# PE warm-up matmuls in the start-up phase: fewer of them, and one group placed later

A Trainium2 kernel in Tile, reviewed for correctness before it was run.

## The reference

~~~python
import jax, jax.numpy as jnp
from jax import lax
import numpy as np
D_MODEL = 1024
BATCH = 1
SEQ = 1024
DEPTH = 1
DEC_BATCH = 8
DEC_SEQ = 1
PAST_LEN = 8192
PAGE_SIZE = 128
META = 16
CHUNK = 64
CONV_W = 4
M_HEADS = 4
M_DK = 128
M_DV = 256
G_HEADS = 8
G_DK = 128
G_DV = 128
M_QK = M_HEADS * M_DK
M_V = M_HEADS * M_DV
G_QK = G_HEADS * G_DK
G_V = G_HEADS * G_DV
D_MIX = M_V + G_V
CONV_CH = 2 * G_QK + G_V
IN_SIZES = (M_QK, M_QK, M_V, M_V, M_V, M_HEADS, M_HEADS, G_QK, G_QK, G_V, G_V, G_HEADS, G_HEADS)
IN_COLS = sum(IN_SIZES)
IN_SPLITS = tuple(int(s) for s in np.cumsum(IN_SIZES)[:-1])
EPS = 1e-6
kernel_name = "hymba_mlstm_gdn_decoder_step"
def _rms_norm(x, w):
    xf = x.astype(jnp.float32)
    y = xf * lax.rsqrt(jnp.mean(xf * xf, axis=-1, keepdims=True) + EPS) * w.astype(jnp.float32)
    return y.astype(x.dtype)
def _head_rms(h):
    return h * lax.rsqrt(jnp.mean(h * h, axis=-1, keepdims=True) + EPS)
def _l2norm(x):
    return x * lax.rsqrt(jnp.sum(x * x, axis=-1, keepdims=True) + EPS)
def _causal_conv(buf, x, w):
    t = x.shape[1]
    xx = jnp.concatenate([buf.astype(x.dtype), x], axis=1)
    y = xx[:, 0:t] * w[0]
    for j in range(1, CONV_W):
        y = y + xx[:, j:j + t] * w[j]
    return y, xx[:, -(CONV_W - 1):]
def _mlstm_chunk(carry, inp):
    C, n, m = carry
    q, k, v, li, lf = inp
    L = q.shape[1]
    li = jnp.swapaxes(li, 1, 2)
    lf = jnp.swapaxes(lf, 1, 2)
    b = jnp.cumsum(lf, axis=-1)
    causal = jnp.tril(jnp.ones((L, L), dtype=bool))
    logw = jnp.where(causal, b[..., :, None] - b[..., None, :] + li[..., None, :], -jnp.inf)
    g = b + m[..., None]
    m_t = jnp.maximum(g, jnp.max(logw, axis=-1))
    w_prev = jnp.exp(g - m_t)
    p = jnp.exp(logw - m_t[..., None]) * jnp.einsum("bthd,bshd->bhts", q, k)
    num = w_prev[..., None] * jnp.einsum("bthd,bhde->bhte", q, C) + jnp.einsum("bhts,bshe->bhte", p, v)
    den = w_prev * jnp.einsum("bthd,bhd->bht", q, n) + jnp.sum(p, axis=-1)
    h = num / jnp.maximum(jnp.abs(den), jnp.exp(-m_t))[..., None]
    a = b[..., -1:] - b + li
    g_end = b[..., -1] + m
    m_new = jnp.maximum(g_end, jnp.max(a, axis=-1))
    ws = jnp.exp(a - m_new[..., None])
    dec = jnp.exp(g_end - m_new)
    C_new = dec[..., None, None] * C + jnp.einsum("bhs,bshd,bshe->bhde", ws, k, v)
    n_new = dec[..., None] * n + jnp.einsum("bhs,bshd->bhd", ws, k)
    return (C_new, n_new, m_new), jnp.swapaxes(h, 1, 2)
def _gdn_chunk(S, inp):
    q, k, v, beta, g = inp
    L = q.shape[1]
    gc = jnp.cumsum(jnp.swapaxes(g, 1, 2), axis=-1)
    bt = jnp.swapaxes(beta, 1, 2)
    incl = jnp.tril(jnp.ones((L, L), dtype=bool))
    strict = jnp.tril(jnp.ones((L, L), dtype=bool), -1)
    gamma = jnp.where(incl, jnp.exp(jnp.where(incl, gc[..., :, None] - gc[..., None, :], 0.0)), 0.0)
    kk = jnp.einsum("bthd,bshd->bhts", k, k)
    tmat = jnp.eye(L, dtype=q.dtype) + jnp.where(strict, bt[..., :, None] * kk * gamma, 0.0)
    rhs = jnp.concatenate([jnp.einsum("bht,bthe->bhte", bt, v),
                           jnp.einsum("bht,bthd->bhtd", bt * jnp.exp(gc), k)], axis=-1)
    sol = lax.linalg.triangular_solve(tmat, rhs, left_side=True, lower=True, unit_diagonal=True)
    dv = v.shape[-1]
    u, w = sol[..., :dv], sol[..., dv:]
    v_new = u - jnp.einsum("bhtd,bhde->bhte", w, S)
    qk = jnp.einsum("bthd,bshd->bhts", q, k) * gamma
    o = jnp.exp(gc)[..., None] * jnp.einsum("bthd,bhde->bhte", q, S) + jnp.einsum("bhts,bhse->bhte", qk, v_new)
    g_end = gc[..., -1]
    S_new = jnp.exp(g_end)[..., None, None] * S + jnp.einsum("bhs,bshd,bhse->bhde",
                                                             jnp.exp(g_end[..., None] - gc), k, v_new)
    return S_new, jnp.swapaxes(o, 1, 2)
def _chunked(step, carry, xs, first_len):
    bsz, t = xs[0].shape[:2]
    carry, y_head = step(carry, tuple(a[:, :first_len] for a in xs))
    rest = t - first_len
    if rest == 0:
        return carry, y_head
    nc = rest // CHUNK
    xs_rest = tuple(jnp.swapaxes(a[:, first_len:].reshape((bsz, nc, CHUNK) + a.shape[2:]), 0, 1) for a in xs)
    carry, ys = lax.scan(step, carry, xs_rest)
    ys = jnp.swapaxes(ys, 0, 1).reshape((bsz, rest) + ys.shape[3:])
    return carry, jnp.concatenate([y_head, ys], axis=1)
def _layer(x, state, first_len, norm_w, w_in, b_ig, b_fg, w_mnorm, conv_w, a_log, dt_bias, w_gnorm, w_out):
    f32 = jnp.float32
    C, n, m, S, conv_buf = state
    bsz, t, _ = x.shape
    u = _rms_norm(x, norm_w) @ w_in
    (q_m, k_m, v_m, o_m, z_m, i_m, f_m, q_g, k_g, v_g, z_g, b_g, a_g) = jnp.split(u, IN_SPLITS, axis=-1)
    qm = q_m.astype(f32).reshape(bsz, t, M_HEADS, M_DK)
    km = k_m.astype(f32).reshape(bsz, t, M_HEADS, M_DK) * (M_DK ** -0.5)
    vm = v_m.astype(f32).reshape(bsz, t, M_HEADS, M_DV)
    li = i_m.astype(f32) + b_ig.astype(f32)
    lf = jax.nn.log_sigmoid(f_m.astype(f32) + b_fg.astype(f32))
    (C, n, m), hm = _chunked(_mlstm_chunk, (C.astype(f32), n.astype(f32), m.astype(f32)),
                             (qm, km, vm, li, lf), first_len)
    ym = (_head_rms(hm).reshape(bsz, t, M_V) * w_mnorm.astype(f32)
          * jax.nn.sigmoid(o_m.astype(f32)) * jax.nn.silu(z_m.astype(f32)))
    qkv, conv_buf = _causal_conv(conv_buf, jnp.concatenate([q_g, k_g, v_g], axis=-1), conv_w)
    qkv = jax.nn.silu(qkv.astype(f32))
    qg, kg, vg = jnp.split(qkv, (G_QK, 2 * G_QK), axis=-1)
    qg = _l2norm(qg.reshape(bsz, t, G_HEADS, G_DK)) * (G_DK ** -0.5)
    kg = _l2norm(kg.reshape(bsz, t, G_HEADS, G_DK))
    vg = vg.reshape(bsz, t, G_HEADS, G_DV)
    beta = jax.nn.sigmoid(b_g.astype(f32))
    g = -jnp.exp(a_log.astype(f32)) * jax.nn.softplus(a_g.astype(f32) + dt_bias.astype(f32))
    S, og = _chunked(_gdn_chunk, S.astype(f32), (qg, kg, vg, beta, g), first_len)
    yg = (_head_rms(og) * w_gnorm.astype(f32)).reshape(bsz, t, G_V) * jax.nn.silu(z_g.astype(f32))
    y = jnp.concatenate([ym, yg], axis=-1).astype(x.dtype) @ w_out
    return x + y, (C, n, m, S, conv_buf)
def setup_inputs(seed: int = 0) -> dict:
    key = jax.random.key(seed)
    ks = jax.random.split(key, 20)
    nrm = jax.random.normal
    dt = jnp.exp(jax.random.uniform(ks[17], (DEPTH, G_HEADS), minval=np.log(1e-3), maxval=np.log(1e-1)))
    return {
        "x_prompt": nrm(ks[0], (BATCH, SEQ, D_MODEL), jnp.float32),
        "x_sample": nrm(ks[1], (DEC_BATCH, DEC_SEQ, D_MODEL), jnp.float32),
        "state_mlstm_C": 0.1 * nrm(ks[2], (DEPTH, DEC_BATCH, M_HEADS, M_DK, M_DV), jnp.float32),
        "state_mlstm_n": 0.5 * nrm(ks[3], (DEPTH, DEC_BATCH, M_HEADS, M_DK), jnp.float32),
        "state_mlstm_m": 0.5 * nrm(ks[4], (DEPTH, DEC_BATCH, M_HEADS), jnp.float32),
        "state_gdn_S": 0.1 * nrm(ks[5], (DEPTH, DEC_BATCH, G_HEADS, G_DK, G_DV), jnp.float32),
        "state_gdn_conv": nrm(ks[6], (DEPTH, DEC_BATCH, CONV_W - 1, CONV_CH), jnp.float32),
        "meta_tokens": nrm(ks[7], (META, D_MODEL), jnp.float32),
        "norm_w": 1.0 + 0.05 * nrm(ks[8], (DEPTH, D_MODEL), jnp.float32),
        "w_in": nrm(ks[9], (DEPTH, D_MODEL, IN_COLS), jnp.float32) * D_MODEL ** -0.5,
        "b_igate": -2.0 + 0.1 * nrm(ks[10], (DEPTH, M_HEADS), jnp.float32),
        "b_fgate": 3.0 + 0.5 * nrm(ks[11], (DEPTH, M_HEADS), jnp.float32),
        "w_mlstm_norm": 1.0 + 0.05 * nrm(ks[12], (DEPTH, M_V), jnp.float32),
        "conv_w": nrm(ks[13], (DEPTH, CONV_W, CONV_CH), jnp.float32) * CONV_W ** -0.5,
        "a_log": jnp.log(jax.random.uniform(ks[14], (DEPTH, G_HEADS), minval=1.0, maxval=16.0)),
        "dt_bias": dt + jnp.log(-jnp.expm1(-dt)),
        "w_gdn_norm": 1.0 + 0.05 * nrm(ks[15], (DEPTH, G_DV), jnp.float32),
        "w_out": nrm(ks[16], (DEPTH, D_MIX, D_MODEL), jnp.float32) * D_MIX ** -0.5,
        "final_norm_w": 1.0 + 0.05 * nrm(ks[18], (D_MODEL,), jnp.float32),
    }
def reference(x_prompt, x_sample, state_mlstm_C, state_mlstm_n, state_mlstm_m, state_gdn_S, state_gdn_conv,
              meta_tokens, norm_w, w_in, b_igate, b_fgate, w_mlstm_norm, conv_w, a_log, dt_bias,
              w_gdn_norm, w_out, final_norm_w):
    f32 = jnp.float32
    dtp = x_prompt.dtype
    bsz = x_prompt.shape[0]
    xp = jnp.concatenate([jnp.broadcast_to(meta_tokens.astype(dtp)[None], (bsz, META, D_MODEL)), x_prompt], axis=1)
    xs = x_sample
    n_new = x_sample.shape[1]
    new_p = []
    new_s = []
    for l in range(DEPTH):
        params = (norm_w[l], w_in[l], b_igate[l], b_fgate[l], w_mlstm_norm[l], conv_w[l],
                  a_log[l], dt_bias[l], w_gdn_norm[l], w_out[l])
        st_p = (jnp.zeros((bsz, M_HEADS, M_DK, M_DV), f32), jnp.zeros((bsz, M_HEADS, M_DK), f32),
                jnp.zeros((bsz, M_HEADS), f32), jnp.zeros((bsz, G_HEADS, G_DK, G_DV), f32),
                jnp.zeros((bsz, CONV_W - 1, CONV_CH), dtp))
        xp, sp = _layer(xp, st_p, META, *params)
        st_s = (state_mlstm_C[l], state_mlstm_n[l], state_mlstm_m[l], state_gdn_S[l], state_gdn_conv[l])
        xs, ss = _layer(xs, st_s, n_new, *params)
        new_p.append(sp)
        new_s.append(ss)
    y_prompt = _rms_norm(xp[:, META:], final_norm_w)
    y_sample = _rms_norm(xs, final_norm_w)
    dts = x_sample.dtype
    p_C = jnp.stack([s[0] for s in new_p]).astype(dtp)
    p_n = jnp.stack([s[1] for s in new_p]).astype(dtp)
    p_m = jnp.stack([s[2] for s in new_p]).astype(dtp)
    p_S = jnp.stack([s[3] for s in new_p]).astype(dtp)
    p_conv = jnp.stack([s[4] for s in new_p]).astype(dtp)
    s_C = jnp.stack([s[0] for s in new_s]).astype(dts)
    s_n = jnp.stack([s[1] for s in new_s]).astype(dts)
    s_m = jnp.stack([s[2] for s in new_s]).astype(dts)
    s_S = jnp.stack([s[3] for s in new_s]).astype(dts)
    s_conv = jnp.stack([s[4] for s in new_s]).astype(dts)
    return (y_prompt, y_sample, p_C, p_n, p_m, p_S, p_conv, s_C, s_n, s_m, s_S, s_conv)
_drawn_inputs = setup_inputs
def setup_inputs(seed=0):
    import zlib
    import numpy as np
    out = dict(_drawn_inputs(seed))
    spreads = {}
    factors = {'w_mlstm_norm': 5.292, 'w_gdn_norm': 2.735}
    for name, (base, spread) in spreads.items():
        noise = np.random.default_rng([zlib.crc32(name.encode()), seed]).standard_normal(out[name].shape)
        drawn = base * np.exp(spread * noise) if base else spread * noise
        out[name] = __import__('jax').numpy.asarray(drawn.astype(out[name].dtype))
    for name, factor in factors.items():
        out[name] = (out[name] * factor).astype(out[name].dtype)
    return out
~~~

## The kernel before

This version passed the check below.

Parts that the change does not touch are left out, as marked.

~~~python
from bisect import bisect_right
from contextlib import ExitStack
import numpy as np
import concourse.bacc as bacc
import concourse.bass as bass
import concourse.tile as tile
from concourse import mybir
from concourse._compat import with_exitstack
from concourse.bass_utils import run_bass_kernel_spmd
F32 = mybir.dt.float32
F32R = mybir.dt.float32r
I32 = mybir.dt.int32
AF = mybir.ActivationFunctionType
ALU = mybir.AluOpType
PSUM = bass.MemoryType.PSUM
DRAM = bass.MemoryType.DRAM
P = 128
D = 1024
KT = D // P
META = 16
SEQ = 1024
NS = 8
TP = META + SEQ
NT = TP + NS
MH, GH = 4, 8
NCH = 1 + SEQ // P
EPS = 1e-6
BIG = 1e30
MDK = 128.0
BLOCKS_ALL = [(0, 350), (350, 350), (700, 348)]
BLOCKS_Q = [(META - 4, 346), (META + 342, 346), (META + 688, 344)]
BLOCKS_FIRST = [(0, 272), (272, 256), (528, 256), (784, 264)]
BLOCKS_GATE = [(16, 344), (360, 344), (704, 344)]
QM, KM, VM, OM, ZM, IM, FM = 0, 512, 1024, 2048, 3072, 4096, 4100
QG, KG, VG, ZG, BG, AG = 4104, 5128, 6152, 7176, 8200, 8208
WSPLIT = [slice(0, 3), slice(3, 6), slice(6, 8)]
# ... lines 37 to 48 left out
class Plan:
    LAT, SLACK, DMA, POOL, QUEUED = 0.2, 1.0, 2.5, 1.0, 8
    SELF = dict(pe=0.0, dve=0.127, act=0.142, pool=0.102)
# ... lines 52 to 79 left out
        if op == "dma_start":
            load = getattr(out.tensor, "space", DRAM) != DRAM
            start = max([self.clock[eng], self.read.get(self.key(out), 0.0), self.dmas[-self.QUEUED]] + [self.done.get(self.key(x), (0.0, ""))[0] for x in ins])
            self.clock[eng] = start + 0.42
            self.clock["gen"] = max(self.clock["gen"], start) + 0.45
            size = 4 * int(np.prod(out.shape))
            run = min(4 * self.run_of(out), 4 * self.run_of(ins[0]))
            rate = 2.2e5 if ins[0].ap[0][0] == 0 else 3.6e5
            self.clock["dma"] = max(self.clock["dma"], self.clock["gen"] + 0.65) + max(size / rate, size / run * 2.5e-3 if load else 0.0)
            self.dmas.append(self.clock["dma"] + (0.9 if load else 0.45))
            self.done[self.key(out)] = self.dmas[-1], "dma"
            self.read[self.key(ins[0])] = max(self.read.get(self.key(ins[0]), 0.0), self.dmas[-1])
            return
        start = self.clock[eng]
        for x in ins:
            t, e = self.done.get(self.key(x), (0.0, eng))
            if e != eng:
                start = max(start, t + self.LAT)
            elif eng == "pool" or self.place.get(self.key(x)) == x.offset:
                start = max(start, t + self.SELF[eng])
        for x in (*ins, out):
            t, e = self.last.get(self.key(x), (0.0, eng))
            if e != eng:
                start = max(start, t + self.LAT)
        start = max(start, self.old.get(out.tensor.name, 0.0))
        if out.tensor.name in self.war:
            start = max(start, self.read.get(self.key(out), 0.0) + self.LAT)
        ptr = sum(free(x) == 1 for x in ins[1:])
        if eng == "pe":
            k, m = free(ins[1]), free(ins[0])
            if op == "transpose":
                cost = 0.11
            elif ins[0].dtype == F32R:
                cost = max(0.107, 0.417e-3 * k + 0.0145)
            elif m > 64 or m < 32:
                cost = 1.67e-3 * max(m, k)
            else:
                cost = max(1e-3 * m, 0.4e-3 * k if k > P else 0.0) + (0.0 if self.tiled else 0.32)
            self.tiled = op != "transpose" and 32 <= m <= 64
        elif eng == "dve":
            if op in ("transpose", "tensor_reduce"):
                n, cost = free(ins[0]), 1.55e-3
            else:
                cost = 1.04e-3 if len(ins) > ptr + (op[0] == "s") else 1.15e-3 if op == "memset" else 0.6e-3
            cost = 0.07 + n * cost + 0.06 * ptr
        elif eng == "act":
            cost = 0.05 + n * 0.83e-3 + 0.09 * ptr + (0.09 if extra is not None else 0.0)
        else:
            cost = 0.3 + 0.165 * n if power else 0.255 + n * 1.75e-3 if ins else 0.025 + n * 0.85e-3
        if eng == "pool":
            self.ports[0].append(start)
            self.ports[1].append(start + cost)
        elif eng == "dve" and self.shares(op, out, ins):
            i = bisect_right(self.ports[0], start) - 1
            if i >= 0:
                start = max(start, self.ports[1][i])
        self.clock[eng] = start + cost
        for x in ins:
            self.read[self.key(x)] = max(self.read.get(self.key(x), 0.0), start + cost)
        for x in (*ins, out):
            if self.key(x) in self.psum:
                self.last[self.key(x)] = start + cost, eng
        for x in (out, extra):
            if x is not None:
                self.done[self.key(x)] = start + cost, eng
                self.place[self.key(x)] = x.offset
    def shares(self, op, out, ins):
        if any(self.key(x) in self.psum for x in (*ins, out)):
            return False
        return sum(int(np.prod(x.shape[1:])) > 1 for x in ins) > 1 or op in ("tensor_copy", "tensor_scalar", "memset")
    def follow(self, t, old):
        self.read[t.tensor.name] = self.old[t.tensor.name] = self.read.get(old, 0.0) + self.LAT
    def when(self, x, wait):
        t, e = self.done.get(self.key(x), (0.0, ""))
        return t + (self.DMA if e == "dma" else wait + self.POOL * (e == "pool"))
    def take(self, tag, bufs, t):
        names, name = self.banks.setdefault(tag, [""] * bufs), self.key(t)
        self.psum.add(name)
        self.last[name] = self.last.get(names[-bufs], (0.0, ""))
        names.append(name)
    def room(self, tag, bufs):
        names = self.banks.get(tag)
        return self.last.get(names[-bufs], (0.0, ""))[0] + self.LAT if names else 0.0
    def add(self, gen, wait=0.45):
        self.threads.append([gen, 0.0, wait])
    def at(self, t):
        x = t[1]
        if callable(x):
            if not x():
                return None
            t[1] = x = 0.0
        return self.clock[x] - self.SLACK if isinstance(x, str) else x
    def step(self, t):
        try:
            x = next(t[0])
        except StopIteration:
            return False
        if isinstance(x, tuple):
            t[1] = self.done.get(self.key(x[0]), (0.0, ""))[0] + x[1]
        else:
            t[1] = 0.0 if x is None else x if callable(x) or isinstance(x, (str, float)) else self.when(x, t[2])
        return True
    @staticmethod
    def run_of(x):
        n = 1
        for stride, k in reversed(x.ap[1:]):
            if stride != n:
                break
            n *= k
        return n
    def run(self, filler):
        fill = [filler, 0.0, self.LAT]
        while fill or self.threads:
            now, first = self.clock["pe"], None
            for t in self.threads + ([fill] if fill else []):
                at = self.at(t)
                if at is not None and (first is None or at < first[0]):
                    first = at, t
                    if at <= now:
                        break
            assert first, "no thread can go on"
            at, t = first
            self.clock["pe"] = max(now, at)
            if not self.step(t):
                if t is fill:
                    fill = None
                else:
                    self.threads.remove(t)
class Ring:
    def __init__(self, plan, make, bufs):
        self.plan, self.make, self.idle, self.names = plan, make, list(range(bufs)), {}
    def can(self, k=1):
        return len(self.idle) >= k
    def get(self, *args):
        i = self.idle.pop(0)
        t = self.make(i, *args)
        self.old, self.names[i] = self.names.get(i), t.tensor.name
        self.plan.follow(t, self.old)
        return i, t
    def free(self, i):
        self.idle.append(i)
SCRATCH = 1024
GRAIN = 4
LOADW = 0.3
ISPLIT = (8, 10, 12)
RISE = (4, 6, 3)
MERGE = 0.5
SAMPLE = 1.5
ZS = (1, 2, 2, 1, 1, 1, 0, 0)
ORDERS = ((2, 3, 0, 1), (0, 1, 2, 3), (0, 1, 2, 3), (2, 3, 0, 1))
def weight_tiles():
    t = []
    for h in range(GH):
        t += [QG + P * h, KG + P * h, VG + P * h]
    for h in range(MH):
        t += [QM + P * h, KM + P * h, VM + 2 * P * h, VM + 2 * P * h + P]
    t += [ZG + P * h for h in range(GH)]
    for j in range(2 * MH):
        t += [OM + P * j, ZM + P * j]
    return t
def chunk(c):
    return (0, META) if c == 0 else (META + P * (c - 1), P)
@with_exitstack
def hymba_kernel(ctx: ExitStack, tc: tile.TileContext, a: dict, o: dict):
    nc = tc.nc
    plan = Plan()
    dve, act, pool, pe = (
        Engine(plan, n, e) for n, e in (("dve", nc.vector), ("act", nc.scalar), ("pool", nc.gpsimd), ("pe", nc.tensor)))
    sp = Engine(plan, "sp", nc.sync)
    ctx.enter_context(tc.manual_schedule())
    cp = ctx.enter_context(tc.tile_pool(name="cp", bufs=1))
    dr = ctx.enter_context(tc.tile_pool(name="dr", bufs=1, space=DRAM))
    ps = ctx.enter_context(tc.tile_pool(name="ps", bufs=4, space=PSUM))
    BANKS = dict(pj=2, s=4, k=2)
    def bank(tag, name):
        t = ps.tile([P, 512], F32, tag=tag, name=name, bufs=BANKS[tag])
        plan.take(tag, BANKS[tag], t)
        return t
    def room(tag):
        return plan.room(tag, BANKS[tag])
    def pst(name):
        return bank("s", name)
    def pst2(name):
        return bank("k", name)
    ident = cp.tile([P, P], F32, name="ident")
    cst = cp.tile([P, 3, P], F32, name="cst")
    triu, mneg, sel = (cst[:, i, :] for i in range(3))
    prm = cp.tile([P, 120], F32, name="prm")
    nw, wmn, wgn, gbias, cw = prm[:, 0:8], prm[:, 8:16], prm[:, 16:17], prm[:, 17:18], prm[:, 18:114]
    m16, neg16 = prm[:, 114:115], prm[:, 115:116]
    ones = cp.tile([P, P], F32, name="ones")
    mhalf = cp.tile([P, 8], F32, name="mhalf")
    pool.memset(mhalf, -0.5)
    phalf = cp.tile([P, NCH], F32, name="phalf")
    alog = cp.tile([P, GH], F32, name="alog")
    xp = ctx.enter_context(tc.tile_pool(name="xp", bufs=1))
    xht = xp.tile([P, 32 * 264], F32R, tag="xh", name="xht")
    xlt = xp.tile([P, 32 * 264], F32R, tag="xl", name="xlt")
    xh, xl = (t[:, 0 : KT * NT].rearrange("p (k t) -> p k t", k=KT) for t in (xht, xlt))
    wp = ctx.enter_context(tc.tile_pool(name="wp", bufs=2))
    wrs = []
    def load_w(src, name, wr=None):
        if wr is None:
            wr = wp.tile([P, KT, P], F32, tag="wr", name=f"wr{name}")
            plan.read[wr.tensor.name] = plan.read.get(wrs[-2], 0.0) if len(wrs) > 1 else 0.0
            wrs.append(wr.tensor.name)
        sp.dma_start(wr, src)
        hl = []
        def split(ks, part, eng=dve):
            if not hl:
                hl.extend(wp.tile([P, KT, P], F32R, tag=f"w{i}", name=f"w{i}{name}") for i in "hl")
            wh, wl = hl
            if part == 0:
                act.copy(wh[:, ks], wr[:, ks])
            else:
                eng.tensor_tensor(out=wl[:, ks], in0=wr[:, ks], in1=wh[:, ks].bitcast(F32), op=ALU.subtract)
        return hl, split, wr
    def product(pt, n, wh, wl, xs, start=True, stop=True, apart=False):
        kinds = [(wh, 0), (wh, 1)] + ([] if wl is None else [(wl, 0)])
        terms = [(kk, *kind) for kind in kinds for kk in range(KT)] if apart else [(kk, *kind) for kk in range(KT) for kind in kinds]
        for k, (kk, w_, i) in enumerate(terms):
            pe.matmul(pt[:, 0:n], w_[:, kk, :], xs(kk)[i], start=start and k == 0, stop=stop and k == len(terms) - 1)
            if k % GRAIN == GRAIN - 1:
                yield None
    def project(name, block, b, hl, evac, need=None, end=None, apart=False):
        (c0, n), (wh, wl) = block, hl
        ks = [i for i in range(NCH) if chunk(i)[0] < c0 + n and sum(chunk(i)) > c0]
        yield lambda: all(("xc", i) in done for i in ks)
        yield max(xdone[i] for i in ks)
        yield lambda: pjs[0] - pjs[1] < 2
        yield room("pj")
        pt = bank("pj", f"pj{name}_{b}")
        pjs[0] += 1
        yield from product(pt, n, wh, wl, lambda kk: (xh[:, kk, c0 : c0 + n], xl[:, kk, c0 : c0 + n]), apart=apart)
        evacq.append((need, lambda: evac(pt, c0, n), end))
        flush()
    pjs, evacq = [0, 0], []
    def ready():
        return bool(evacq) and (evacq[0][0] is None or evacq[0][0]())
    def flush():
        while ready():
            need, evac, end = evacq.pop(0)
            pjs[1] += 1
            evac()
            if end:
                end()
    def late_evacs():
        while not (("x",) in done and not evacq):
            yield lambda: ready() or ("x",) in done and not evacq
            flush()
    def project_all(jobs, hls):
        evacs = []
        for b, block in enumerate(jobs[0]["blocks"]):
            for i, it in enumerate(jobs):
                if b == 0:
                    yield has("split") if len(jobs) > 1 and i else None
                    if hls[i][1] is not None:
                        yield hls[i][len(jobs) == 1]
                    if it["cond"]:
                        yield it["cond"]
                    evacs.append(it["evac"]())
                last = b == len(it["blocks"]) - 1
                yield from project(it["name"], block, b, hls[i], evacs[i], it.get("need"), it["end"] if last else None, len(jobs) > 1 and b == 0)
    gp = ctx.enter_context(tc.tile_pool(name="gp", bufs=1))
    rows_d = dr.tile([2, 12 * NCH, P], F32, name="rows_d")
    sgate_d = dr.tile([NS, 28], F32, name="sgate_d")
    ngc = gp.tile([P, NCH, GH], F32, name="ngc")
    egc = gp.tile([P, NCH, GH], F32, name="egc")
    negc = gp.tile([P, NCH, GH], F32, name="negc")
    ews = gp.tile([P, NCH, GH], F32, name="ews")
    egend = gp.tile([P, NCH, GH], F32, name="egend")
    bq = gp.tile([P, NCH + 1, GH], F32, name="bq")
    cc = gp.tile([P, NCH, MH], F32, name="cc")
    mt = gp.tile([P, MH, NCH + 1], F32, name="mt")
    dec = gp.tile([P, NCH, MH], F32, name="dec")
    ws = gp.tile([P, NCH, MH], F32, name="ws")
    em = gp.tile([P, NCH, MH], F32, name="em")
    sgb = gp.tile([P, NS, 28], F32, name="sgb")
    wk = ctx.enter_context(tc.tile_pool(name="wk", bufs=2))
    ebuf = []
    for i in range(2):
        ebuf.append(gp.tile([P, 8, P], F32, name=f"ebuf{i}"))
    db = gp.tile([P, 8, P], F32, name="db")
    wa = gp.tile([P, 4, P], F32, name="wa")
    wb = gp.tile([P, 4, P], F32, name="wb")
    hst = gp.tile([P, GH + MH, 8], F32, name="hst")
    rsg = [(gp.tile([P, 1, 8], F32, name=f"rsm{h}"), 0) for h in range(MH)]
    rsg += [(gp.tile([P, GH, 8], F32, name="rsg"), h) for h in range(1)]
    rsg += [(rsg[MH][0], h) for h in range(1, GH)]
    rst = gp.tile([P, GH, 8], F32, name="rst")
    usam = gp.tile([P, 24, NS], F32, name="usam")
    pcv = gp.tile([P, 24, 3], F32, name="pcv")
    o_d = dr.tile([GH, P, 8, P], F32, name="o_d")
    h_d = dr.tile([2 * MH + GH, P, D], F32, name="h_d")
    hs = gp.tile([P, 16, NS], F32, name="hs")
    def w(tag, shape, name, bufs=2):
        t, names = wk.tile([P] + shape, F32, tag=tag, name=name, bufs=bufs), wnames.setdefault(tag, [""] * bufs)
        plan.follow(t, names[-bufs])
        names.append(t.tensor.name)
        return t
    wnames = {}
    small = gp.tile([P, 16, P], F32, name="small")
    plan.split(small, P)
    plan.war.add(small.tensor.name)
    PIECES, turns = dict(vt=(0, 2), wv=(2, 2), S=(4, 3), R=(7, 2), qs=(9, 2), oo=(11, 3)), {}
    def piece(tag):
        first, n = PIECES[tag]
        turns[tag] = k = turns.get(tag, -1) + 1
        return small[:, first + k % n, :]
    def ring(tag, bufs):
        tags = [f"{tag}{i}" for i in range(bufs)] + ["B", "E"]
        return Ring(plan, lambda i, shape, name, dt=F32: wk.tile([P] + shape, dt, tag=tags[i], name=name, bufs=1), bufs)
    r_cr = ring("cr", 6)
    r_kq, r_v, r_gm, r_N = ring("kq", 3), ring("v", 4), ring("gm", 3), ring("N", 2)
    done = set()
    def has(*key):
        return lambda: key in done
    junk0, xjunk = (e.rearrange("p a b -> p (a b)") for e in (ebuf[1], ebuf[0]))
    xs, xdone = [], {}
    for i, r in enumerate((r_N, r_kq, r_v, r_v, r_v, r_v, r_gm, r_gm, r_gm)):
        xs.append((r, *r.get([D], f"xt{i}")))
    warm = w("xss", [2], "warm", NCH + 1)
    nrow = wk.tile([1, D], F32, tag="E", name="nrow", bufs=1)
    wgr = wp.tile([P, KT, P], F32, tag="wr", name="wrg")
    wgh_ = wk.tile([P, KT, P], F32R, tag="B", name="whg", bufs=1)
    wrs.append(wgr.tensor.name)
    n0 = META + NS
    d0 = gp.tile([n0, n0], F32, name="d0")
    dve.memset(ones, 1.0)
    act.dma_start(nrow, a["norm_w"].unsqueeze(0))
    sp.dma_start(xs[1][2], a["x_p"][0:P, :])
    act.dma_start(xs[0][2][0:META], a["meta"])
    act.dma_start(xs[0][2][META:n0], a["x_s"])
    act.dma_start(ident, a["cst"][:, 0])
    sp.dma_start(xs[2][2], a["x_p"][P : 2 * P, :])
    act.activation(warm[:, 0:1], mhalf[:, 0:1], AF.Tanh)
    sp.dma_start(wgr, a["w_gate"])
    sp.dma_start(prm, a["prm"])
    wfirst = [load_w(a["wt"][1], "g0_1", db)]
    for i in (3, 4):
        sp.dma_start(xs[i][2], a["x_p"][P * (i - 1) : P * i, :])
    wfirst.append(load_w(a["wt"][2], "g0_2"))
    sp.dma_start(cst, a["cst"][:, 1:4])
    sp.dma_start(alog, a["a_log"].partition_broadcast(P))
    for i in range(5, NCH):
        sp.dma_start(xs[i][2], a["x_p"][P * (i - 1) : P * i, :])
    wgs = [t.rearrange("p k (g b c) -> p k g b c", g=4, b=2) for t in (wgh_, wgr)]
    nwb = [pst2(f"nwb{i}") for i in range(2)]
    def x_sum(i, eng):
        n, xt = n0 if i == 0 else P, xs[i][2]
        ss = w("xss", [2], f"xss{i}", NCH + 1)
        if eng is dve:
            dve.scalar_tensor_tensor(
                out=xjunk[0:n], in0=xt[0:n], scalar=1.0 / D, in1=xt[0:n], op0=ALU.mult, op1=ALU.mult, accum_out=ss[0:n, 0:1])
        else:
            act.activation(junk0[0:n], xt[0:n], AF.Square, scale=D ** -0.5, accum_out=ss[0:n, 0:1])
        pool.tensor_scalar(ss[0:n, 0:1], ss[0:n, 0:1], EPS, None, op0=ALU.add)
        pool.tensor_tensor(out=ss[0:n, 1:2], in0=ss[0:n, 0:1], in1=mhalf[0:n, 0:1], op=ALU.pow)
        return ss
    def x_norm(i, ss):
        xt = xs[i][2]
        ends = []
        for j in range(2):
            half = slice(512 * j, 512 * j + 512)
            dve.scalar_tensor_tensor(out=xt[:, half], in0=xt[:, half], scalar=ss[:, 1:2], in1=nwb[j], op0=ALU.mult, op1=ALU.mult)
            ends.append(plan.done[xt.tensor.name][0] + 0.3)
        return ends
    def x_turn(i, j):
        xt = xs[i][2]
        pt = pst(f"xtp{i}_{j}").rearrange("p (k t) -> p k t", k=4)
        for k in range(4):
            kk = 4 * j + k
            pe.transpose(pt[:, k, :], xt[:, P * kk : P * kk + P], ident)
        return pt
    def x_low(dst, src, eng=dve):
        eng.tensor_tensor(out=xl[dst], in0=src, in1=xh[dst].bitcast(F32), op=ALU.subtract)
        plan.done.pop(xl.tensor.name)
        plan.done.pop(xh.tensor.name, None)
    def place(i, j):
        return slice(None), slice(4 * j, 4 * j + 4), slice(chunk(i)[0], chunk(i)[0] + P)
    def turning(pt, n):
        for _ in range(n):
            pe.matmul(pt[:, 0:P], ones, ones, start=True, stop=True)
    def x_first():
        rise = pst("rise")
        turning(rise, RISE[0])
        for j in range(2):
            pe.matmul(nwb[j], ones[0:1, :], nrow[:, 512 * j : 512 * j + 512], start=True, stop=True)
        turning(rise, RISE[1])
        ss = {1: x_sum(1, act), 2: x_sum(2, act)}
        x_norm(1, ss[1])
        x0 = xs[0][2][0:n0]
        pt = {(1, j): x_turn(1, j) for j in range(2)}
        ss[0] = x_sum(0, dve)
        for j in range(2):
            act.copy(xh[place(1, j)], pt[1, j])
        p0 = pst("xtp0")[:, 0 : KT * n0].rearrange("p (k t) -> p k t", k=KT)
        for k in range(KT):
            pe.transpose(p0[:, k, :], x0[:, P * k : P * k + P], ident[0:n0, 0:n0])
        turning(rise, RISE[2])
        x_norm(2, ss[2])
        act.copy(wgs[0][:, :, :, 0], wgs[1][:, :, :, 0])
        act.activation(d0, ident[0:n0, 0:n0], AF.Copy, scale=ss[0][0:n0, 1:2])
        pool.tensor_tensor(out=wgs[0][:, :, :, 1], in0=wgs[1][:, :, :, 1], in1=wgs[0][:, :, :, 0].bitcast(F32), op=ALU.subtract)
        t0 = junk0[:, 0 : KT * n0].rearrange("p (k t) -> p k t", k=KT)
        dve.tensor_tensor(out=t0, in0=p0, in1=nw.unsqueeze(2).to_broadcast([P, KT, n0]), op=ALU.mult)
        pt[2, 0] = x_turn(2, 0)
        act.copy(xh[place(2, 0)], pt[2, 0])
        b0 = rise[:, P : P + n0]
        pe.matmul(b0, ones[0:n0, :], d0, start=True, stop=True)
        pt[2, 1] = x_turn(2, 1)
        dve.tensor_tensor(out=t0, in0=t0, in1=b0.unsqueeze(1).to_broadcast([P, KT, n0]), op=ALU.mult)
        act.copy(xh[place(2, 1)], pt[2, 1])
        parts = [((slice(None), slice(None), slice(d, d + s1 - s0)), t0[:, :, s0:s1]) for s0, s1, d in ((0, META, 0), (META, n0, TP))]
        for dst, src in parts:
            act.copy(xh[dst], src)
        ready = plan.clock["act"]
        for j in range(2):
            for i in (1, 2):
                x_low(place(i, j), pt[i, j])
        for dst, src in parts:
            x_low(dst, src, pool)
        for i in range(3):
            xdone[i] = ready
            xs[i][0].free(xs[i][1])
            done.add(("xc", i))
        first = [split for _, split, _ in wfirst]
        for part, eng in ((0, act), (1, dve)):
            for ks in WSPLIT:
                first[0](ks, part, eng)
        ss = {3: x_sum(3, act)}
        for ks in WSPLIT:
            first[1](ks, 0)
        for ks in WSPLIT[0:2]:
            first[1](ks, 1, pool)
        ss[4] = x_sum(4, act)
        first[1](WSPLIT[2], 1, pool)
        done.add(("split",))
        for i in (3, 4):
            plan.add(x_prep(i, x_norm(i, ss[i])))
        yield None
    def x_prep(i, ends=None):
        if not ends:
            yield has("xc", i - 2)
            yield xs[i][2], 0.3
            ss = x_sum(i, act)
            yield ss, 0.3
            ends = x_norm(i, ss)
        for j in range(2):
            yield ends[j]
            pt = x_turn(i, j)
            yield pt, 0.3
            act.copy(xh[place(i, j)], pt)
            x_low(place(i, j), pt)
        xdone[i] = plan.clock["dve"]
        done.add(("xc", i))
        xs[i][0].free(xs[i][1])
    def settings():
        pool.memset(phalf, 0.5)
        yield has("xc", 8)
        dve.tensor_scalar(wgh, wgn, 0.5, None, op0=ALU.mult)
        dve.tensor_scalar(wmq, wmn, 0.25, None, op0=ALU.mult)
        yield lambda: all(("xc", i) in done for i in range(NCH))
        for e in (ebuf[0], ebuf[1], db, wa, wb):
            pool.memset(e, 0.0)
            yield "pool"
        for e in vas:
            pool.memset(e[:, 256:257], 1.0)
        f0 = fold[:, 0:32]
        dve.tensor_tensor(out=f0, in0=ident[:, 0:32], in1=ident[:, 32:64], op=ALU.add)
        for i in (2, 3):
            dve.tensor_tensor(out=f0, in0=f0, in1=ident[:, 32 * i : 32 * i + 32], op=ALU.add)
        for i in (1, 2, 3):
            act.copy(fold[:, 32 * i : 32 * i + 32], f0)
    gr = wk.tile([P, NT], F32, tag="E", name="gr", bufs=1)
    gi, gbig = r_kq.get([2 * TP], "gb")
    goff = [0]
    def gtile(name, shape, n=P):
        size = int(np.prod(shape))
        ap = gbig[0:n, goff[0] : goff[0] + size]
        goff[0] += size
        if len(shape) == 2:
            ap = ap.rearrange("p (a b) -> p a b", a=shape[0])
        elif len(shape) == 3:
            ap = ap.rearrange("p (a b c) -> p a b c", a=shape[0], b=shape[1])
        return ap
    def evac_gate(pt, c0, n):
        act.activation(gr[:, c0 : c0 + n], pt[:, 0:n], AF.Identity, bias=gbias)
    gate_job = dict(src=a["w_gate"], name="g", blocks=BLOCKS_FIRST, cond=None, evac=lambda: evac_gate, end=lambda: done.add(("gr",)))
    def gates():
        G = gtile("G", [NCH + 1, 4, 8])
        dve.memset(G, 0.0)
        yield has("gr")
        yield gr
        toks = [(i,) + chunk(i) for i in range(NCH)] + [(NCH, TP, NS)]
        for grp in (toks[0:1], toks[1:5], toks[5:9], toks[9:10]):
            pt = pst(f"gtp{grp[0][0]}").rearrange("p (i c) -> p i c", i=4)
            n = grp[0][2]
            for j, (i, c0, n) in enumerate(grp):
                pe.transpose(pt[0:n, j, :], gr[:, c0 : c0 + n], ident)
            i0, m = grp[0][0], len(grp)
            yield pt
            p4 = pt[0:n, 0:m].rearrange("p i (g c) -> p i g c", g=4)
            act.copy(G[0:n, i0 : i0 + m], p4[:, :, :, 0:8])
            dve.tensor_tensor(out=G[0:n, i0 : i0 + m], in0=G[0:n, i0 : i0 + m], in1=p4[:, :, :, 16:24], op=ALU.add)
        NG = NCH + 1
        yield gbig
        dve.tensor_scalar(G[:, :, 1, :], G[:, :, 1, :], -1.0, None, op0=ALU.mult)
        X = G[:, :, 1::2, :]
        A2 = gtile("A2", [GH])
        act.activation(A2, alog, AF.Exp)
        e1 = gtile("e1", [NG, 2, 8])
        z = gtile("z", [NG, 2, 8])
        z2 = gtile("z2", [NG, 2, 8])
        pl = gtile("pl", [NG, 2, 8])
        tb = gtile("tb", [NG, GH])
        act.activation(tb, G[:, :, 2, :], AF.Tanh, scale=0.5)
        dve.scalar_tensor_tensor(out=e1, in0=X, scalar=-1.0, in1=X, op0=ALU.mult, op1=ALU.max)
        yield gbig
        act.activation(e1, e1, AF.Exp, scale=-1.0)
        yield gbig
        dve.tensor_scalar(z, e1, 2.0, None, op0=ALU.add)
        dve.reciprocal(z, z)
        dve.tensor_tensor(out=z, in0=z, in1=e1, op=ALU.mult)
        dve.tensor_tensor(out=z2, in0=z, in1=z, op=ALU.mult)
        dve.tensor_scalar(pl, z2, 1.0 / 17, None, op0=ALU.mult)
        for d in (15, 13, 11, 9, 7, 5, 3):
            dve.scalar_tensor_tensor(out=pl, in0=pl, scalar=1.0 / d, in1=z2, op0=ALU.add, op1=ALU.mult)
        dve.scalar_tensor_tensor(out=pl, in0=pl, scalar=1.0, in1=z, op0=ALU.add, op1=ALU.mult)
        dve.tensor_scalar(z2, X, 0.0, None, op0=ALU.max)
        dve.scalar_tensor_tensor(out=pl, in0=pl, scalar=2.0, in1=z2, op0=ALU.mult, op1=ALU.add)
        GL = gtile("GL", [NG, 12])
        dve.scalar_tensor_tensor(
            out=GL[:, :, 0:8], in0=pl[:, :, 1, :], scalar=-1.0,
            in1=A2.unsqueeze(1).to_broadcast([P, NG, GH]), op0=ALU.mult, op1=ALU.mult)
        dve.tensor_scalar(GL[:, :, 8:12], pl[:, :, 0, 0:4], -1.0, None, op0=ALU.mult)
        dve.tensor_scalar(GL[:, 0, :], GL[:, 0, :], m16, None, op0=ALU.mult)
        dve.tensor_scalar(bq, tb, 0.125, 0.125, op0=ALU.mult, op1=ALU.add)
        yield gbig
        cps = pst("cps")
        pe.matmul(cps[:, 0 : NCH * 12], triu, GL[:, 0:NCH, :].rearrange("p c x -> p (c x)"), start=True, stop=True)
        C = gtile("C", [NCH, 16])
        yield cps
        dve.tensor_copy(C[:, :, 0:12], cps[:, 0 : NCH * 12].rearrange("p (c x) -> p c x", x=12))
        bb = C[:, :, 8:12]
        gc = C[:, :, 0:8]
        dve.tensor_scalar(ngc, gc, -1.0, None, op0=ALU.mult)
        R = gtile("R", [12, NCH])
        Rc = R.rearrange("p x c -> p c x")
        dve.tensor_copy(Rc[:, :, 0:8], gc)
        dve.tensor_tensor(out=cc, in0=G[:, 0:NCH, 0, 0:4], in1=bb, op=ALU.subtract)
        dve.tensor_scalar(cc[:, 0, :], cc[:, 0, :], neg16, None, op0=ALU.add)
        dve.tensor_copy(Rc[:, :, 8:12], cc)
        yield gbig
        rps = pst("rps")
        pe.transpose(rps[0 : NCH * 12, 0:P], R.rearrange("p x c -> p (x c)"), ident)
        RR = gtile("RR", [2, P])
# ... lines 637 to 653 left out
        EB = gtile("EB", [NCH, 16])
# ... lines 655 to 673 left out
        ML = gtile("ML", [NCH, MH])
# ... lines 675 to 786 left out
    def gdn_prep(h):
# ... lines 788 to 796 left out
        for c4 in (0, 1, 5):
# ... lines 798 to 804 left out
            for c in range(c4, c + 1):
                T = chunk(c)[1]
# ... lines 807 to 816 left out
            for c in range(c4, c + 1):
                T = chunk(c)[1]
# ... lines 819 to 824 left out
        nd = dr.tile([4 * 8 + 1, 32, 32], F32, tag="nd", name=f"nd{h}", bufs=2)
        ed = dr.tile([4 * 8 + 1, 32, 32], F32, tag="ed", name=f"ed{h}", bufs=2)
# ... lines 827 to 832 left out
    def gdn_inverse(h):
# ... lines 834 to 836 left out
        B = wk.tile([nb, 32, 32], F32, tag="B", name=f"B{h}", bufs=1)
        E = wk.tile([nb, 32, 32], F32, tag="E", name=f"E{h}", bufs=1)
        tmp = wk.tile([nb, 256], F32, tag="tmp", name=f"tmp{h}", bufs=1)
# ... lines 840 to 851 left out
    def gdn_merge(h):
# ... lines 853 to 857 left out
        em0 = wk.tile([32, 32], F32, tag="em0", name=f"em0{h}")
# ... lines 859 to 912 left out
    def gdn_chain(h):
# ... lines 914 to 938 left out
        S = None
        yield pre[0][1]
        for c in range(NCH):
# ... lines 942 to 945 left out
            R = vt
            if c > 0:
                pe.matmul(sk[:, P : 2 * P], kc, S, start=True, stop=True)
                pe.matmul(tp[:, 3 * P : 4 * P], qc, S, start=True, stop=True)
                R = piece("R")
# ... lines 951 to 977 left out
            S = Sn
# ... lines 979 to 987 left out
    srow = gp.tile([P, 4 * P], F32, name="srow")
    plan.split(srow, 2 * P)
    squares = gp.tile([P, GH, 32], F32, name="squares")
    fold = gp.tile([P, P], F32, name="fold")
# ... lines 992 to 1067 left out
    def gdn_sample():
# ... lines 1069 to 1114 left out
        vb_d = dr.tile([64, P], F32, name="vb_d")
        sn = sqs
        def lane(first, sb, vb):
# ... lines 1118 to 1121 left out
            for h in range(first, GH, 4):
# ... lines 1123 to 1168 left out
                vsb = wk.tile([2 * NS, P], F32, tag="vsb", name=f"vsb{h}")
# ... lines 1170 to 1200 left out
    msam = gp.tile([P, 4, MH, NS], F32, name="msam")
# ... lines 1202 to 1240 left out
    v_d = dr.tile([2 * MH, P, D], F32, name="v_d")
    plan.split(v_d, P * D)
    vas = [gp.tile([P, 258], F32, name=f"va{i}") for i in range(2)]
# ... lines 1244 to 1271 left out
    def mlstm_chain(h):
# ... lines 1273 to 1309 left out
        for c in range(NCH):
            T = chunk(c)[1]
# ... lines 1312 to 1357 left out
    def mlstm_sample():
# ... lines 1359 to 1390 left out
        vb_d = dr.tile([2, MH, NS, P], F32, name="mvb_d")
# ... lines 1392 to 1395 left out
        vsb = wk.tile([64, P], F32, tag="vsb", name="mvsb")
# ... lines 1397 to 1457 left out
    NO = SEQ + NS
    HALF = SEQ // 2
    gs = gp.tile([P, 16, NS], F32, name="gs")
    ys = gp.tile([P, 20, NS], F32, name="ys")
    wgh = gp.tile([P, 1], F32, name="wgh")
    wmq = gp.tile([P, 8], F32, name="wmq")
    s_d = dr.tile([GH, P, HALF], F32, name="s_d")
    c_d = dr.tile([GH, P, 5, HALF], F32, name="c_d")
# ... lines 1466 to 1540 left out
    g_d = dr.tile([GH, P, SEQ], F32, name="g_d")
# ... lines 1542 to 1602 left out
    ADD, SUB = ALU.add, ALU.subtract
    PRODUCTS = (
# ... lines 1605 to 1612 left out
    LEFT = (None, (s_d, None), (c_d, 0), (c_d, 2), (c_d, 3), (c_d, 1), (c_d, 4))
    NP, NI = len(PRODUCTS), 4
# ... lines 1615 to 1617 left out
    DEEP = 3
    def places():
# ... lines 1620 to 1623 left out
        for i in range(2):
            yield has("split", i)
            t = wp.tile([P, 2 * HALF], F32, tag="wr", name=f"wout{i}")
# ... lines 1627 to 1636 left out
        for tag, old in (("xh", xht), ("xl", xlt)):
            t = xp.tile([P, 32 * 264], F32, tag=tag, name=f"region{tag}")
# ... lines 1639 to 1658 left out
    def pair(n):
        if n < DEEP:
            pairs.append([wp.tile([P, D], F32R, tag=f"w{i}", name=f"ow{i}{n}") if n < 2 else r_v.get([D], f"ow{i}{n}", F32R)[1] for i in "hl"])
# ... lines 1662 to 1939 left out
_OUTS = {
# ... lines 1941 to 1989 left out
def build(nc, shapes):
    a = {k: nc.dram_tensor(f"in_{k}", s, F32, kind="ExternalInput").ap() for k, s in shapes.items()}
    o = {k: nc.dram_tensor(f"out_{k}", s, F32, kind="ExternalOutput").ap() for k, s in _OUTS.items()}
# ... lines 1993 to 2002 left out
~~~

## The change

The kernel opens with dummy `ones` by `ones` matmuls into a scratch PSUM bank, so that the tensor engine's clock has risen before the projections start. The change shortens the first two groups, so that the `norm_w` broadcast and the first token transposes are not held up. It moves the third group behind the `b0` broadcast and the second half of the tile 2 transposes, where the tensor engine would otherwise idle while the other engines finish the normalisation. No result depends on the dummy products.

~~~diff
--- before.py
+++ after.py
@@ -221,9 +221,9 @@
 SCRATCH = 1024
 GRAIN = 4
 LOADW = 0.3
 ISPLIT = (8, 10, 12)
-RISE = (4, 6, 3)
+RISE = (2, 2, 3)
 MERGE = 0.5
 SAMPLE = 1.5
 ZS = (1, 2, 2, 1, 1, 1, 0, 0)
 ORDERS = ((2, 3, 0, 1), (0, 1, 2, 3), (0, 1, 2, 3), (2, 3, 0, 1))
@@ -475,9 +475,8 @@
             act.copy(xh[place(1, j)], pt[1, j])
         p0 = pst("xtp0")[:, 0 : KT * n0].rearrange("p (k t) -> p k t", k=KT)
         for k in range(KT):
             pe.transpose(p0[:, k, :], x0[:, P * k : P * k + P], ident[0:n0, 0:n0])
-        turning(rise, RISE[2])
         x_norm(2, ss[2])
         act.copy(wgs[0][:, :, :, 0], wgs[1][:, :, :, 0])
         act.activation(d0, ident[0:n0, 0:n0], AF.Copy, scale=ss[0][0:n0, 1:2])
         pool.tensor_tensor(out=wgs[0][:, :, :, 1], in0=wgs[1][:, :, :, 1], in1=wgs[0][:, :, :, 0].bitcast(F32), op=ALU.subtract)
@@ -487,8 +486,9 @@
         act.copy(xh[place(2, 0)], pt[2, 0])
         b0 = rise[:, P : P + n0]
         pe.matmul(b0, ones[0:n0, :], d0, start=True, stop=True)
         pt[2, 1] = x_turn(2, 1)
+        turning(rise, RISE[2])
         dve.tensor_tensor(out=t0, in0=t0, in1=b0.unsqueeze(1).to_broadcast([P, KT, n0]), op=ALU.mult)
         act.copy(xh[place(2, 1)], pt[2, 1])
         parts = [((slice(None), slice(None), slice(d, d + s1 - s0)), t0[:, :, s0:s1]) for s0, s1, d in ((0, META, 0), (META, n0, TP))]
         for dst, src in parts:
~~~

## The check

The check is the build for the chip, then a run in the instruction-level simulator with its race detector on. The run must end, and the outputs must be finite and agree with the reference within bounds. The ways it can end:

A. it passes
B. a data race: two accesses to the same memory (SBUF, PSUM or DRAM) that nothing orders, a PSUM bank conflict among them
C. a semaphore race: a wait that different increments can meet, or an increment or clear that is not ordered with a wait and can change what the wait sees
D. deadlock or hang: instructions wait on each other for ever, whether the build finds the cycle, the simulator stops, or the run times out
E. NaN or inf turns up in an output or on the way
F. wrong values: finite, but they differ from the reference by more than the check allows
G. a read of memory that was never written or still holds another tile's data, or an access out of bounds
H. the build refuses the kernel: no space, an operand or instruction that the hardware rules do not allow, or a check of the builder such as low-precision accumulation
I. the chip stops the program with an error

## The review, before the run

**Data in `rise`.** `turning` writes `rise[:, 0:128]`, and `b0` is `rise[:, 128:152]` (`n0 = 24`). The moved matmuls now run after the `b0` matmul with `start=True`. As the Trainium skill's PSUM page states, such a matmul clears written-bits over the bank but leaves data outside its own columns. `b0` is a finished single-matmul group that only DVE reads afterwards, so its values survive. Safe.

**Bank conflict.** PE now writes `rise` shortly before DVE reads `b0` from the same bank. The columns differ, but the framework orders same-bank accesses within one tensor. `dve.tensor_tensor(out=t0, in0=t0, in1=b0...)` therefore waits for the three moved matmuls. That rules out a collision, but it creates a dependency of DVE on matmuls behind `x_turn(2, 1)` that did not exist before.

**Slots of tag "s".** `BANKS = dict(pj=2, s=4, k=2)` gives four. `nwb` uses tag "k" and does not count. `x_first` makes six "s" tiles, in this order of first write:
1. `rise`
2. `xtp1_0`
3. `xtp1_1`
4. `xtp0`, which makes four in use
5. `xtp2_0`, which takes the slot of `xtp0`, released by `dve.tensor_tensor(out=t0, in0=p0, ...)`; that line comes earlier
6. `xtp2_1`, which needs a fifth place

When `x_turn(2, 1)` comes up, the holders are:
- `rise`, until its last accessor is done.
- `xtp1_0` and `xtp1_1`, until the `x_low` calls further down.
- `xtp2_0`, also until its `x_low`.

**Before the change.** The last accessor of `rise` was the DVE multiply by `b0`. It needed only the `b0` matmul, which precedes `x_turn(2, 1)` on PE. DVE read `b0`, `rise` was released, and the transposes went on. The margin was exactly zero slots, but there was no cycle.

**After the change.** PE order is the `b0` matmul, four transposes into `xtp2_1`, then three matmuls into `rise`.
- The transposes wait for a slot.
- `rise` cannot be released until the three matmuls behind those transposes have run.
- The other three holders are freed only by `x_low` on DVE. Those calls stand behind the `b0` multiply in DVE order, and that multiply waits for the same three matmuls.

Every way to a free slot leads back to PE work queued behind the blocked transposes.

**Can PE take the matmuls first?** They are ready, and a reordering scheduler could move them ahead of the transposes. This kernel enters `tc.manual_schedule()`, though. It also builds its PE order deliberately, with `Plan`, `GRAIN` yields and the guard `pjs[0] - pjs[1] < 2`, which keeps a bank from being requested before an evacuation is traced. That points to program order being kept on each engine. The supplied code does not prove it, and this is the main uncertainty.

**Checked and found safe.**
- `RISE[0] = 2` still makes `rise` the first "s" tile written, and `ones` is set by `dve.memset(ones, 1.0)` first.
- `d0` is written by ACT before the `b0` matmul reads it.
- `x_norm(2, ss[2])` does not touch `rise`.
- `t0` lives in `ebuf[1]`, and its accesses are unchanged.
- No shape, dtype or useful product changes, so there is no numeric effect.
- The modelled PE clock shifts, so later threads may interleave differently, but they are held by `done` flags and ring counts.

**Least trusted place.** `pt[2, 1] = x_turn(2, 1)` followed by `turning(rise, RISE[2])`: a new "s" tile is asked for while a full tag still includes a tile that PE writes later. Placing `turning` before `x_turn(2, 1)` would avoid the cycle.

Chances: A 27%, B 4%, C 1%, D 60%, E 1%, F 2%, G 2%, H 2%, I 1%.

Forecast: D

## The result

The version deadlocked.

~~~text
DeadlockException: Deadlock detected!
Tile xtp2_1_227 (needed by I-228, InstMatmult from kernel.py::43) is waiting for a slot of tag 's' of pool 'ps' (bufs=4); all of that tag's slots are held by rise_172, xtp1_0_189, xtp1_1_194, xtp2_0_220.
Tile wrz0_351 (needed by I-352, InstDMACopy from kernel.py::43) is waiting for a slot of tag 'wr' of pool 'wp' (bufs=2); all of that tag's slots are held by wrg0_0_349, wrg0_2_146.
If the tiles on a line above must be live at the same time, raise bufs= for their tag or give some of them another tag.
  line 1998, in kernel: build(nc, {k: v.shape for k, v in arrays.items()})
  line 1993, in build: with tile.TileContext(nc, schedule_with_timeline_sim=True) as tc:
~~~

## The repair

A later version passed the same check. Against the failing version:

~~~diff
--- before.py
+++ after.py
@@ -216,19 +216,19 @@
         self.old, self.names[i] = self.names.get(i), t.tensor.name
         self.plan.follow(t, self.old)
         return i, t
     def free(self, i):
         self.idle.append(i)
 SCRATCH = 1024
 GRAIN = 4
 LOADW = 0.3
 ISPLIT = (8, 10, 12)
-RISE = (2, 2, 3)
+RISE = (2, 2)
 MERGE = 0.5
 SAMPLE = 1.5
 ZS = (1, 2, 2, 1, 1, 1, 0, 0)
 ORDERS = ((2, 3, 0, 1), (0, 1, 2, 3), (0, 1, 2, 3), (2, 3, 0, 1))
 def weight_tiles():
     t = []
     for h in range(GH):
         t += [QG + P * h, KG + P * h, VG + P * h]
     for h in range(MH):
@@ -480,21 +480,20 @@
         act.copy(wgs[0][:, :, :, 0], wgs[1][:, :, :, 0])
         act.activation(d0, ident[0:n0, 0:n0], AF.Copy, scale=ss[0][0:n0, 1:2])
         pool.tensor_tensor(out=wgs[0][:, :, :, 1], in0=wgs[1][:, :, :, 1], in1=wgs[0][:, :, :, 0].bitcast(F32), op=ALU.subtract)
         t0 = junk0[:, 0 : KT * n0].rearrange("p (k t) -> p k t", k=KT)
         dve.tensor_tensor(out=t0, in0=p0, in1=nw.unsqueeze(2).to_broadcast([P, KT, n0]), op=ALU.mult)
         pt[2, 0] = x_turn(2, 0)
         act.copy(xh[place(2, 0)], pt[2, 0])
         b0 = rise[:, P : P + n0]
         pe.matmul(b0, ones[0:n0, :], d0, start=True, stop=True)
+        dve.tensor_tensor(out=t0, in0=t0, in1=b0.unsqueeze(1).to_broadcast([P, KT, n0]), op=ALU.mult)
         pt[2, 1] = x_turn(2, 1)
-        turning(rise, RISE[2])
-        dve.tensor_tensor(out=t0, in0=t0, in1=b0.unsqueeze(1).to_broadcast([P, KT, n0]), op=ALU.mult)
         act.copy(xh[place(2, 1)], pt[2, 1])
         parts = [((slice(None), slice(None), slice(d, d + s1 - s0)), t0[:, :, s0:s1]) for s0, s1, d in ((0, META, 0), (META, n0, TP))]
         for dst, src in parts:
             act.copy(xh[dst], src)
         ready = plan.clock["act"]
         for j in range(2):
             for i in (1, 2):
                 x_low(place(i, j), pt[i, j])
         for dst, src in parts:
~~~

## Which parts matter

Each of these was run through the same check:

- only the part of the repair at lines 225 to 225 (from `RISE = (2, 2, 3)`) of the failing version: was refused by the build ("IndexError: tuple index out of range /   line 1939, in hymba_kernel: plan.run(filler()) /   line 203, in run: if not self.step(t):")
- only the part of the repair at lines 489 to 491 (from `pt[2, 1] = x_turn(2, 1)`) of the failing version: passed the check

## Why

**The fault.** Two adjacent lines in `x_first` cause it:

`pt[2, 1] = x_turn(2, 1)`
`turning(rise, RISE[2])`

The first line needs a new bank of tag `s`. The second adds three later writes to an old bank of the same tag.

**Code order.** `BANKS` gives tag `s` four banks. The tiles are first written in this order: `rise`, `xtp1_0`, `xtp1_1`, `xtp0`, `xtp2_0`, `xtp2_1`. `xtp2_0` can follow `xtp0`, because the last reader of `xtp0` is the earlier multiply by `nw`. At `xtp2_1`, the waiter, four older tiles are still live, and they are the four the tool names: `rise_172, xtp1_0_189, xtp1_1_194, xtp2_0_220`. All four holders precede the waiter in code order. Each has a last access that comes after the waiter's first write.

**The circle.**
- The transposes into `xtp2_1` wait for a bank.
- `rise` is released only after its last accessors, which now include the three matmuls of `turning`. They stand behind those transposes on PE, and PE did not take them first.
- The other three holders are released after the `x_low` calls on DVE. Those stand behind the multiply that reads `b0`, a view of `rise`. That multiply now follows the three matmuls in code and shares their bank, so by the same-bank ordering it waits for them.

In the version before, the last accessor of `rise` was that multiply. From PE it needed nothing later than the `b0` matmul, which precedes `x_turn(2, 1)` there. It could therefore finish and release `rise` while the transposes waited.

**The second tool line.** `wrz0_351` waits for tag `wr`, held in part by `wrg0_2_146`. In code order, `wrg0_2` is loaded before `x_first`, and its split `first[1](ks, 0)` runs on ACT after `act.copy(xh[place(2, 1)], pt[2, 1])`. That copy waits for the blocked transposes. This line reads as a consequence: the repair leaves the weight tiles alone and the check passes.

**The repair.** The part at lines 489 to 491 passed alone, so it decides. It drops `turning(rise, RISE[2])` and moves the multiply ahead of `x_turn(2, 1)`. Nothing on PE behind the waiter touches `rise` any more. That is a cure, since a bank really becomes free. It also gives up the third warm-up group instead of moving it. The products of that group were never read.

`RISE = (2, 2)` has no part in the cure. Alone it ends in "IndexError: tuple index out of range", because `RISE[2]` is still used. The shortening from `(4, 6, ...)` to `(2, 2, ...)` is harmless, as the passing version keeps it.

**Not settled.** The passing part makes two edits at once.
- Dropping `turning` alone would restore the old order of `x_turn(2, 1)` and the multiply, which passed before. That makes it the likely sufficient edit (not run).
- Moving the multiply alone would leave `rise` held. Whether an `x_low` could then free `xtp1_0` is not shown (not run).
- Placing `turning` before `x_turn(2, 1)` should also break the circle and keep the warm-up (not run).

## On a chip

The build stops with the exception, so no program reaches a chip. The same waits in a program would be an unsatisfiable set of dependencies, which the Trainium skill's page "Debugging Trainium Hangs" lists as a cause of kernel hangs. No chip run is shown.

## The review in hindsight

The review was right in cause and letter. The deciding step was the slot count at `x_turn(2, 1)`: it listed `rise`, `xtp1_0`, `xtp1_1` and `xtp2_0` as holders, exactly the tool's four. It then asked for each one's last accessor: "Every way to a free slot leads back to PE work queued behind the blocked transposes."

The comparison with the version before mattered as much. It showed that a full tag had been harmless because the release of `rise` hung on a DVE operation that needed no later PE work.

The open point was whether PE could take the ready matmuls first. The review named this, leaned on `tc.manual_schedule()`, and kept 27% for a pass. The result fits program order on PE.

One part stayed thin. That the multiply waits for matmuls in other columns of the bank was stated from the same-bank rule, and the argument that the three `xtp` holders cannot free themselves rests on it. No run isolates that step. The remedy it offered, `turning` ahead of `x_turn(2, 1)`, is likewise not run.

## What to carry to other kernels

When an access to an old tile is moved later, check every new tile of the same tag that is first written in between: the move lengthens the old tile's life across those requests. If the tag is full at such a request, find what each holder's release waits for. A release that hangs on another engine's work can come while the requester waits if that work does not itself wait, directly or through others, for the requester or for work behind it; one that hangs on work behind the requester in the same engine's order cannot, where that order is kept, as under `tc.manual_schedule()`. This holds for dummy work too, since matmuls whose results nobody reads still hold a bank.
